# A change to a kernel

A Trainium2 kernel in raw Bass. Each change is traced through the code before it is run; then its result is given, and at the end why.

## The inputs

From the reference program:

~~~python
D_MODEL = 2048
BATCH = 1
SEQ = 256
DEPTH = 1
MLA_HEADS = 8
MLA_Q_RANK = 512
MLA_KV_RANK = 256
MLA_NOPE_DIM = 128
MLA_ROPE_DIM = 64
MLA_V_DIM = 128
MLA_QK_DIM = MLA_NOPE_DIM + MLA_ROPE_DIM
MLA_Q_BLOCK = 128
MOBA_HEADS = 8
MOBA_HEAD_DIM = 128
MOBA_BLOCK = 256
MOBA_TOPK = 3
MOBA_Q_CHUNK = 32
MLA_WIDTH = MLA_HEADS * MLA_V_DIM
MOBA_WIDTH = MOBA_HEADS * MOBA_HEAD_DIM
MIX_WIDTH = MLA_WIDTH + MOBA_WIDTH
IN_SPLITS = (MLA_Q_RANK, MLA_KV_RANK, MLA_ROPE_DIM, MOBA_WIDTH, MOBA_WIDTH, MOBA_WIDTH)
IN_PROJ_DIM = sum(IN_SPLITS)
FFN_DIM = 5632
ROPE_THETA = 10000.0
NORM_EPS = 1e-6
NEG_INF = -1e30
kernel_name = "hymba_mla_moba_macaron_block"
_drawn_inputs = setup_inputs
def setup_inputs(seed: int = 0) -> dict:
    key = jax.random.key(seed)
    ks = jax.random.split(key, 24)
    def w(k, fan_in, fan_out):
        return jax.random.normal(k, (DEPTH, fan_in, fan_out), jnp.float32) * fan_in ** -0.5
    def g(k, n):
        return 1.0 + 0.02 * jax.random.normal(k, (DEPTH, n), jnp.float32)
    return {
        "x": jax.random.normal(ks[0], (BATCH, SEQ, D_MODEL), jnp.float32),
        "ffn1_pre_g": g(ks[1], D_MODEL),
        "ffn1_w_gate": w(ks[2], D_MODEL, FFN_DIM),
        "ffn1_w_up": w(ks[3], D_MODEL, FFN_DIM),
        "ffn1_w_down": w(ks[4], FFN_DIM, D_MODEL),
        "ffn1_post_g": g(ks[5], D_MODEL),
        "mix_pre_g": g(ks[6], D_MODEL),
        "w_in": w(ks[7], D_MODEL, IN_PROJ_DIM),
        "mla_q_norm_g": g(ks[8], MLA_Q_RANK),
        "mla_kv_norm_g": g(ks[9], MLA_KV_RANK),
        "mla_w_uq": w(ks[10], MLA_Q_RANK, MLA_HEADS * MLA_QK_DIM),
        "mla_w_ukv": w(ks[11], MLA_KV_RANK, MLA_HEADS * (MLA_NOPE_DIM + MLA_V_DIM)),
        "mla_out_g": g(ks[12], MLA_WIDTH),
        "moba_out_g": g(ks[13], MOBA_WIDTH),
        "w_out": w(ks[14], MIX_WIDTH, D_MODEL),
        "mix_post_g": g(ks[15], D_MODEL),
        "ffn2_pre_g": g(ks[16], D_MODEL),
        "ffn2_w_gate": w(ks[17], D_MODEL, FFN_DIM),
        "ffn2_w_up": w(ks[18], D_MODEL, FFN_DIM),
        "ffn2_w_down": w(ks[19], FFN_DIM, D_MODEL),
        "ffn2_post_g": g(ks[20], D_MODEL),
    }
def setup_inputs(seed=0):
    import zlib
    import numpy as np
    out = dict(_drawn_inputs(seed))
    spreads = {}
    factors = {'ffn1_pre_g': 3.056,
     'ffn1_post_g': 4.423,
     'mla_q_norm_g': 6.387,
     'mla_kv_norm_g': 4.056,
     'mla_out_g': 22.667,
     'moba_out_g': 21.73,
     'mix_post_g': 10.629,
     'ffn2_pre_g': 19.875,
     'ffn2_post_g': 35.069}
    for name, (base, spread) in spreads.items():
        noise = np.random.default_rng([zlib.crc32(name.encode()), seed]).standard_normal(out[name].shape)
        drawn = base * np.exp(spread * noise) if base else spread * noise
        out[name] = __import__('jax').numpy.asarray(drawn.astype(out[name].dtype))
    for name, factor in factors.items():
        out[name] = (out[name] * factor).astype(out[name].dtype)
    return out
~~~

## The kernel

This version passes the check below. Parts that the changes do not touch are left out, as marked.

~~~python
from collections import namedtuple
from contextlib import ExitStack
import numpy as np
import concourse.bass as bass
from concourse import mybir
P = 128
TILES = 2
TOKENS = P * TILES
D = 2048
DC = D // P
FFN = 5632
FB = 256
N_FB = FFN // FB
FC = FFN // P
HEADS = 8
HD = 128
ROPE = 64
Q_RANK, KV_RANK = 512, 256
QC, KVC = Q_RANK // P, KV_RANK // P
BANK = 512
RAW = 4
PIECE = 2048
# ... lines 23 to 26 left out
UNITS = (N_FB - DENSE) // 2
PAIRS, D_PAIRS = 5, 3
W_CHUNKS, D_CHUNKS = 2 * PAIRS, 2 * D_PAIRS
PLAIN_CHUNKS = (DC - W_CHUNKS) // 2
OPERAND, D_OPERAND, PLAIN_WIDTH = PAIRS * BANK, D_PAIRS * BANK, PLAIN_CHUNKS * BANK
EPS = 1e-6
MASKED = -1e30
MOBA_SCALE = float(HD) ** -0.5
MLA_SCALE = float(HD + ROPE) ** -0.5
IN_BLOCKS, UQ_BLOCKS, UKV_BLOCKS, OUT_BLOCKS = 8, 4, 4, 4
LAT = KV_RANK + ROPE
UQ_WIDTH = 2 * (HD + ROPE)
GU1 = 0
DOWN1 = GU1 + 4 * N_FB
DP = 32
IN = DOWN1 + DP
UQ = IN + 4 * IN_BLOCKS
UKV = UQ + UQ_BLOCKS
OUT = UKV + UKV_BLOCKS
GU2 = OUT + 4 * OUT_BLOCKS
DOWN2 = GU2 + 4 * N_FB
PIECES = DOWN2 + DP
HALF = DP // 2
# ... lines 50 to 65 left out
G_ROWS = 4 * DC + QC + KVC
# ... lines 67 to 78 left out
def piece(first, i=0, step=0):
    return Piece(first + step * i, first % RAW, fills_before(first) + (step // RAW) * i, first % 2)
Unit = namedtuple("Unit", "u even")
FIRST, SECOND, LAST, TAIL = (Unit(n, n % 2 == 0) for n in (1, 2, UNITS, UNITS + 1))
# ... lines 83 to 89 left out
L_A, L_B, L_C, L_D = range(PLAIN)
# ... lines 91 to 105 left out
D_ORDER = (O_P1, O_P3, O_P2, O_P7, O_P5, O_P6, O_P4)
D_GROUPS = 4
D_STEPS = len(D_ORDER) * D_GROUPS
D_HALF = D_STEPS // 2
# ... lines 110 to 112 left out
DOWN_QUAD_AT = {R22: 0, R11: 1, R21: 2, R12: 3}
OP_RAW = {O_P1: R11, O_P3: R22, O_P7: R22, O_P6: R11, O_P5: R12, O_P2: R21, O_P4: R21}
DOWN_RAW = {O_P1: R11, O_P3: R22, O_P7: R22, O_P6: R11, O_P5: R12, O_P2: R21, O_P4: R21}
def build_layer(nc, x, xT_in, stream, paired, gains, post_gains, rope, out):
    ctx = ExitStack()
    with ctx:
        def sb(name, shape, dt=F32, stack=ctx):
            return stack.enter_context(nc.sbuf_tensor(name, shape, dt))
# ... lines 121 to 130 left out
        rows = sb("rows", [P, TILES, D])
        raw = sb("raw", [P, RAW + 1, PIECE])
        with ExitStack() as s:
            w_tail = sb("w_tail", [P, 4, PIECE], F32, s)
        w_hi = sb("w_hi", [P, 2, PIECE], F32R)
        w_lo = sb("w_lo", [P, 2, PIECE], F32R)
        with ExitStack() as s:
            act_hi = sb("act_hi", [P, DC, TOKENS], F32R, s)
            act_lo = sb("act_lo", [P, DC, TOKENS], F32R, s)
# ... lines 140 to 152 left out
        with ExitStack() as s:
            sb("first_hid", [P, 4, TOKENS], F32, s)
            ahead = sb("ahead", [P, RAW, PIECE], F32, s)
            a11_hi = sb("a11_hi", [P, PAIRS, P], F32R, s)
# ... lines 157 to 162 stand in the diff
        v1 = sb("v1", [P, TILES, HEADS * HD])
        heads = sb("heads", [P, TILES, D])
# ... lines 165 to 167 left out
        with ExitStack() as s:
            hid_split = sb("hid_split", [P, 2, 2, 2, TOKENS], F32R, s)
# ... lines 170 to 175 stand in the diff
        lat_hi = sb("lat_hi", [P, QC + KVC, TOKENS], F32R)
        lat_lo = sb("lat_lo", [P, QC + KVC, TOKENS], F32R)
        with ExitStack() as s:
# ... lines 179 to 213 left out
        ident = sb("ident", [P, P])
        mask = sb("mask", [P, 2 * P])
        gain = sb("gain", [P, G_ROWS])
# ... lines 217 to 222 left out
        banks = ctx.enter_context(nc.psum_tensor("banks", [P, 8, BANK], F32))
# ... lines 224 to 235 left out
        lo_ready = sem("lo_ready")
# ... lines 237 to 239 left out
        piece_used = sem("piece_used")
        tile0_done = sem("tile0_done")
        rows_ready = sem("rows_ready")
        quad_turned = sem("quad_turned")
        act_hi_ready = sem("act_hi_ready")
        act_ready = sem("act_ready")
# ... lines 246 to 249 left out
        taken = sem("taken")
# ... lines 251 to 277 left out
        hid_lo_ready = sem("hid_lo_ready")
        down_hi_ready = sem("down_hi_ready")
        down_lo_ready = sem("down_lo_ready")
# ... lines 281 to 284 left out
        side_ready = sem("side_ready")
        end_kept = sem("end_kept")
        end_step = sem("end_step")
        end_added = sem("end_added")
        y_scaled = sem("y_scaled")
# ... lines 290 to 306 left out
        def cut(t, slot, chunks, width):
            return t[:, slot, 0:chunks * width].rearrange("p (c n) -> p c n", c=chunks)
        def result(block, t):
            return banks[:, 2 * (block % 2) + t, :]
        def tile_of(t):
            return slice(t * P, (t + 1) * P)
        def quarter(k):
            return slice(k * BANK, (k + 1) * BANK)
        def down_banks(half, t):
            return ((6, 0), (2, 4))[half][t]
# ... lines 317 to 319 left out
        def act_split(turn, c):
# ... lines 321 to 326 stand in the diff
            return quads[:, QUAD_AT[q], :]
        def down_quad(q):
            at = DOWN_QUAD_AT[q] * D_OPERAND
# ... lines 330 to 386 left out
        def down_piece_of(stage, n):
            return Piece(stage + n, (4, 3)[n % 2], plain_fills(GU1 if stage == DOWN1 else GU2, TAIL, L_C) + n // 2,
                         n % 2)
# ... lines 390 to 429 left out
        def rs_of(job, t=TILES - 1):
# ... lines 431 to 433 left out
        def _(sp):
# ... lines 435 to 525 left out
            def load_down_stage(stage, gain_row_use):
# ... lines 527 to 531 left out
                for n in range(1, D_STEPS):
# ... lines 533 to 546 left out
                    last = group == D_GROUPS - 1
# ... lines 548 to 550 left out
                    elif op == O_P5 and not last:
                        sp.wait_ge(down_lo_ready, down_step(stage, n))
                        load_down_quad(stage, group + 1, R12)
                    elif op == O_P6 and not last:
                        sp.wait_ge(down_sum_ready, down_sum(stage, group, 4))
                        sp.wait_ge(down_lo_ready, down_step(stage, n))
                        load_down_quad(stage, group + 1, R11)
                    elif op == O_P4 and not last:
# ... lines 559 to 566 stand in the diff
                    sp.dma_start(raw[:, pc.slot, :], stream[pc.index, :, :]).then_inc(raw_landed[pc.slot], 16)
            def load_row_late(n, stage):
                sp.wait_ge(piece_used, stage)
                sp.dma_start(gain_row[:, :], post_gains[n, :].partition_broadcast(P)).then_inc(gain_row_landed, 16)
            def load_gain_row(n, uses):
                sp.wait_ge(y_scaled, uses)
                sp.dma_start(gain_row[:, :], post_gains[n, :].partition_broadcast(P)).then_inc(gain_row_landed, 16)
            sp.dma_start(raw[:, 0, 0:PIECE // 2], stream[0, :, 0:PIECE // 2]).then_inc(first_landed, 16)
# ... lines 575 to 672 left out
        @block.scalar
# ... lines 674 to 692 stand in the diff
                    act.wait_ge(squared, squares[0])
                nc.scalar.activation(scratch, of, ACT.Square, accum_out=sumsq[:, tile, col:col + 1])\
                  .then_inc(squared, 1)
                squares[0] += 1
            def gate(stage, b, parity):
                first, job = (B_GU1, R_PRE1) if stage == GU1 else (B_GU2, R_PRE2)
                if not (isinstance(b, int) and b == 0):
                    act.wait_ge(taken, 2 * first + 2 * b)
                for t in range(TILES):
                    nc.scalar.activation(silu[:, t, :], result(parity, t)[:, 0:FB], ACT.Silu,
                                         scale=rs[:, job, t:t + 1]).then_inc(silu_ready, 1)
            def plain_high(stage, v, k):
                if k == L_A and v.u is SECOND.u:
                    free = used(stage, FIRST, B_3)
# ... lines 707 to 822 left out
            def gate_up(stage, turn):
                if turn == 0:
# ... lines 825 to 835 left out
                    for half in range(2):
                        cols = slice(half * PIECE // 2, (half + 1) * PIECE // 2)
                        nc.scalar.activation(w_hi[:, 1, cols], raw[:, 1, cols], ACT.Copy)\
# ... lines 839 to 852 stand in the diff
                        act.wait_ge(rows_landed[t], 16)
                    square(rows[:, t, :], junk[:, :], t, 0)
# ... lines 855 to 857 left out
                act.wait_ge(rs_ready, rs_of(R_PRE1 if stage == GU1 else R_PRE2))
# ... lines 859 to 904 left out
            def side_high(stage, group, k):
# ... lines 906 to 910 left out
                if k == SIDE_SUMS:
                    act.wait_ge(side_summed, 3 * (D_GROUPS * down(stage) + group) + 3)
# ... lines 913 to 916 left out
            def keep_end(stage, half):
# ... lines 918 to 932 stand in the diff
                act.wait_ge(plain_landed[pc.split], 16 * (pc.fills + 1))
                for j in range(2):
                    cols = slice(j * D // 2, (j + 1) * D // 2)
                    nc.scalar.activation(w_hi[:, pc.split, cols], raw[:, pc.slot, cols], ACT.Copy)                      .then_inc(last_hi_ready, 1)
# ... lines 937 to 944 left out
            def down_proj(gu_stage, stage):
# ... lines 946 to 953 left out
                for n in range(1, D_STEPS + 1):
# ... lines 955 to 971 left out
                    elif op == O_P7 and group % 2:
                        keep_end(stage, half)
                    elif op == O_P4 and group < D_GROUPS - 1:
# ... lines 975 to 981 stand in the diff
                for t in range(TILES):
                    ins = nc.scalar.copy(qkT[:, bass.ds(4 * j, 4), tile_of(t)],
# ... lines 984 to 1001 left out
            def keep_k2(j):
                act.wait_ge(turned, T_UKV + j + 1)
                for t in range(TILES):
                    b = banks[:, 4 + t, :].rearrange("p (h n) -> p h n", h=4)
# ... lines 1006 to 1017 stand in the diff
                take_high(piece(IN + 5), 4 * LAT)
                take_high(piece(IN + 6), 4 * LAT)
                take_high(piece(IN + 7), 4 * LAT)
# ... lines 1021 to 1088 left out
            def attention():
                for u in range(2, 2 * HEADS + 2):
# ... lines 1091 to 1100 left out
                    if u in (HEADS + 6, HEADS + 7):
                        turn_high(2, 0, ((0, 1), (2, 3))[u - HEADS - 6])
                    if u == HEADS + 9:
# ... lines 1104 to 1116 stand in the diff
                take_high(piece(OUT + 3))
                turn_high(2, 3)
# ... lines 1119 to 1140 stand in the diff
            square_last()
        @block.vector
# ... lines 1143 to 1157 stand in the diff
            def multiply_hidden(stage, b, bank):
                turns, job, before = (T_GU1, R_PRE1, 0) if stage == GU1 else (T_GU2, R_PRE2, N_FB)
                if not (isinstance(b, int) and b == 0):
                    dve.wait_ge(turned, b + turns)
                for t in range(TILES):
                    dve.wait_ge(silu_ready, b * 2 + (2 * before + t + 1))
# ... lines 1164 to 1243 left out
            def spread_rs(stage):
                job = R_PRE1 if stage == GU1 else R_PRE2
# ... lines 1246 to 1249 left out
                nc.vector.reciprocal(inv[:, 0, :], rs[:, job, :]).then_inc(inv_ready, 1)
# ... lines 1251 to 1257 stand in the diff
                  .then_inc(norm_step, 1)
# ... lines 1259 to 1266 left out
            def sum_pairs(stage):
                def at(op):
# ... lines 1269 to 1278 left out
                nc.vector.tensor_tensor(sum_at(S2), sum_at(S4), at(A11), ALU.subtract).then_inc(norm_step, 1)
                dve.wait_ge(norm_step, 5 * ffn(stage) + 4)
                nc.vector.tensor_tensor(sum_at(S4), at(A12), sum_at(S2), ALU.add).then_inc(norm_step, 1)
# ... lines 1282 to 1285 left out
            def split_a11(stage):
# ... lines 1287 to 1311 stand in the diff
            def take_low_last(pc):
# ... lines 1313 to 1329 left out
                def add(t, k):
                    nc.vector.scalar_tensor_tensor(
                        out=rows[:, t, quarter(k)], in0=scaled[:, t, quarter(k)], scalar=rs[:, R_POST2, t:t + 1],
                        in1=rows[:, t, quarter(k)], op0=ALU.mult, op1=ALU.add).then_inc(rows_ready, 1)
# ... lines 1334 to 1387 left out
            def take_both_down(stage, n):
                take_low_down(down_piece_of(stage, n))
                hid_low_down(stage, down_piece_of(stage, n), n)
# ... lines 1391 to 1452 left out
            def end_third(stage, half):
# ... lines 1454 to 1457 left out
                dve.wait_ge(piece_used, stage + HALF * half + 14)
                end_add(down_banks(half, 1) + 1, 7)
                dve.wait_ge(down_used, down_step(stage, D_HALF * half + 13))
# ... lines 1461 to 1466 stand in the diff
                                        gain_row[:, cols], ALU.mult).then_inc(y_scaled, 1)
            def down_proj(gu_stage, stage, sums_before, gain_loads):
                dve.wait_ge(piece_used, used(gu_stage, LAST, O_P5))
# ... lines 1470 to 1476 left out
                for n in range(1, D_STEPS + 1):
                    half, i = (n - 1) // D_HALF, (n - 1) % D_HALF
# ... lines 1479 to 1487 stand in the diff
                    if n < D_STEPS:
# ... lines 1489 to 1491 left out
                    if i < D_HALF - 1:
                        hid_low_down(stage, pc, ahead)
# ... lines 1494 to 1499 stand in the diff
                        pass
                    elif op == O_P1:
# ... lines 1502 to 1731 left out
            def mix_out():
# ... lines 1733 to 1741 left out
                for n in range(1, OUT_BLOCKS):
                    take_low(piece(OUT + 4 * n))
                    take_low(piece(OUT + 4 * n + 1))
                    for t in range(TILES):
# ... lines 1746 to 1752 stand in the diff
                                        ALU.mult).then_inc(y_scaled, 1)
            for j in range(4):
# ... lines 1755 to 1758 left out
                nc.vector.tensor_tensor(w_lo[:, 0, quarter(j)], raw[:, 0, quarter(j)], w_hi[:, 0, quarter(j)],
                                        ALU.subtract).then_inc(chunk_lo_ready if j < 3 else lo_ready, 1)
                turn_low(0, 0, (j,))
            for half in range(2):
# ... lines 1763 to 1767 left out
                nc.vector.tensor_tensor(w_lo[:, 1, cols], raw[:, 1, cols], w_hi[:, 1, cols],
                                        ALU.subtract).then_inc(lo_ready if half else chunk_lo_ready, 1)
                turn_low(0, 1, (2 * half, 2 * half + 1))
            take_low(piece(GU1 + 2))
            turn_low(0, 2)
            take_low(piece(GU1 + 3))
# ... lines 1774 to 1780 stand in the diff
            attention()
# ... lines 1782 to 1787 left out
        def _(pe):
            def three_passes(out_ap, hi, lo, rhs_hi, rhs_lo, start, stop, chain=False):
                nc.tensor.matmul(out_ap, hi, rhs_hi, start=start, stop=False, skip_group_check=chain)
                nc.tensor.matmul(out_ap, hi, rhs_lo, start=False, stop=False, skip_group_check=chain)
# ... lines 1792 to 1803 stand in the diff
                        c = 4 * k + j
# ... lines 1805 to 1811 stand in the diff
                    pe.wait_ge(mix_lo_half, 1)
                elif early is None:
# ... lines 1814 to 1822 stand in the diff
                        pe.wait_ge(chunk_lo_ready, j + 1)
                    elif early == 0:
                        pe.wait_ge(lo_ready, 1)
                    elif early == 1 and j == 0:
                        pe.wait_ge(chunk_lo_ready, 4)
# ... lines 1828 to 1850 stand in the diff
                pe.wait_ge(lo_ready, made(stage, v, k))
                bank = FAR_BANK if k in (L_B, L_C) else near_bank(owner)
                chunk = W_CHUNKS if k in (L_D, L_B) else W_CHUNKS + PLAIN_CHUNKS
# ... lines 1854 to 1988 left out
            def down_product(gu_stage, stage, n):
# ... lines 1990 to 1998 left out
                for a in range(D_PAIRS):
                    hi, lo = side_act(op, a)
# ... lines 2001 to 2003 left out
            def down_proj(gu_stage, stage):
                blocks = B_GU1 if gu_stage == GU1 else B_GU2
                for half in range(2):
                    down_piece(stage, HALF * half, None if half else 2 * (blocks + N_FB))
# ... lines 2008 to 2021 stand in the diff
                    hi = hid_split[:, pc.split, 0, j, tile_of(t)]
                    lo = hid_split[:, pc.split, 1, j, tile_of(t)]
                    for lhs, rhs in ((hi, rhs_hi), (hi, rhs_lo), (lo, rhs_hi)):
                        mm = nc.tensor.matmul(banks[:, down_banks(1, t) + n, :], lhs, rhs[:, j, quarter(n)],
                                              start=False, stop=True, skip_group_check=True)
                    return mm
                pe.wait_ge(hid_lo_ready, 2 * DP - 1)
# ... lines 2029 to 2060 left out
            def mix_in():
                first_block(IN, B_IN, 1)
# ... lines 2063 to 2069 stand in the diff
                    if i == 1:
                        turn_latent(QC, KVC, 6, Q_RANK, 2 * B_IN + 4)
                        pe.wait_ge(pe_rows, 2)
                        for v in range(2):
                            for t in range(TILES):
                                at = v * TOKENS + t * P
# ... lines 2076 to 2168 left out
            def attention():
                for u in range(3, 2 * HEADS + 3):
# ... lines 2171 to 2177 left out
                    if u == HEADS + 5:
# ... lines 2179 to 2208 stand in the diff
                turn(2, 3)
                for i in range(2, 4):
                    out_piece(piece(OUT + i), i, 0, 2)
                for n in range(1, OUT_BLOCKS):
                    for i in range(4):
# ... lines 2214 to 2220 stand in the diff
            pe.wait_ge(consts_made, 1)
            gate_up(GU1, 0)
# ... lines 2223 to 2240 left out
        groups, cols, chunks, _, width = a.shape
# ... lines 2242 to 2244 left out
        rows, cols = m.shape
# ... lines 2246 to 2248 left out
        both = np.concatenate([gate, up], axis=4)
# ... lines 2250 to 2254 left out
        for half in range(2):
# ... lines 2256 to 2304 left out
~~~

## The check

Each version is built for the chip and then run in the instruction-level simulator with its race detector on. The run must end, and the outputs must be finite and agree with the reference within bounds. A version can fail by a data race, a semaphore race, a deadlock, NaN or inf, wrong values, a read of memory that it has not written, or a refusal by the build. The simulator fills memory that was never written with NaN and refuses most reads of bytes that still belong to an earlier tile.

## Change 1, to the kernel above

~~~diff
--- before.py
+++ after.py
@@ -157,6 +157,8 @@
             a11_lo = sb("a11_lo", [P, PAIRS, P], F32R, s)
             kept7 = sb("kept7", [P, BANK], F32, s)
         with ExitStack() as s:
+            spare = sb("spare", [P, 5, PIECE], F32R, s)
+        with ExitStack() as s:
             mix_hi = sb("mix_hi", [P, DC // 2, TOKENS], F32R, s)
             mix_lo = sb("mix_lo", [P, DC // 2, TOKENS], F32R, s)
         qkT = sb("qkT", [P, 2 * HEADS, TOKENS])
@@ -170,6 +172,8 @@
         with ExitStack() as s:
             op_hi1 = sb("op_hi1", [P, OPERAND], F32R, s)
             silu = sb("silu", [P, TILES, FB], F32, s)
+        with ExitStack() as s:
+            spare_hi = sb("spare_hi", [P, PIECE], F32R, s)
         with ExitStack() as s:
             sb("junk_at", [P, 2, 2, 2, TOKENS], F32, s)
             junk = sb("junk", [P, D], BF16, s)
@@ -321,6 +325,36 @@
             if turn == 2 and c < DC // 2:
                 return mix_hi[:, c, :], mix_lo[:, c, :]
             return act_hi[:, c, :], act_lo[:, c, :]
+        def split_of(pc):
+            at = pc.index if isinstance(pc.index, int) else None
+            if at in (IN, IN + 1):
+                return spare[:, 2 * (at - IN), :], spare[:, 2 * (at - IN) + 1, :]
+            if at == GU2 - 1:
+                return spare[:, 2, :], spare[:, 3, :]
+            if at == GU2 + 1:
+                return spare_hi[:, :], spare[:, 4, :]
+            slot = 1 if at == GU2 else pc.split
+            return w_hi[:, slot, :], w_lo[:, slot, :]
+        def cut_row(t, chunks, width):
+            return t[:, 0:chunks * width].rearrange("p (c n) -> p c n", c=chunks)
+        def split_free(pc):
+            free = {IN + 2: IN - 1, IN + 3: IN, GU2 - 1: OUT + 3, GU2: GU2 - 2, GU2 + 1: OUT + 3, GU2 + 2: GU2 - 1,
+                    GU2 + 3: GU2 + 1}
+            return free.get(pc.index, pc.index - 1) if isinstance(pc.index, int) else pc.index - 1
+        def act_count(turn, k, j, t=None):
+            first = {0: 0, 1: DC, 2: DC + 24, 3: 2 * DC + 24}[turn]
+            if turn in (0, 2):
+                return first + 4 * k + j + 1
+            if k < 2:
+                return first + 8 * (1 if t is None else t) + 4 * k + j + 1
+            return first + 16 + 4 * (k - 2) + j + 1
+        def quads_turned(turn, k, t=None):
+            first = {1: 0, 2: 6, 3: 10}[turn]
+            if turn == 2:
+                return first + k + 1
+            return first + (2 * t + k + 1 if k < 2 else 4 + k - 1)
+        def turned_tile(k, j):
+            return banks[:, 6 + k, tile_of(j)]
         def turned_chunk(turn, c):
             return xT[:, c, :] if turn == 0 else turn_at(turn, c // 4, c % 4)
         def quad_raw(q):
@@ -559,8 +593,10 @@
                         sp.wait_ge(down_lo_ready, down_step(stage, n))
                         load_down_quad(stage, group + 1, R21)
             def load_mix_first():
-                sp.wait_ge(down_lo_ready, D_STEPS)
+                sp.wait_ge(down_lo_ready, D_STEPS - 1)
                 for n in range(RAW):
+                    if n == 1:
+                        sp.wait_ge(down_lo_ready, D_STEPS)
                     if n == RAW - 1:
                         sp.wait_ge(lo_ready, IN)
                     pc = piece(IN + n)
@@ -674,19 +710,39 @@
         def _(act):
             def take_high(pc, width=PIECE):
                 act.wait_ge(raw_landed[pc.slot], 16 * (pc.fills + 1))
-                if not (isinstance(pc.index, int) and pc.index < 2):
-                    act.wait_ge(piece_used, pc.index - 1)
-                nc.scalar.activation(w_hi[:, pc.split, 0:width], raw[:, pc.slot, 0:width], ACT.Copy)\
+                if isinstance(pc.index, int) and pc.index in (IN, IN + 1):
+                    act.wait_ge(hid_lo_ready, DP - 2)
+                    act.wait_ge(side_ready, 3 * D_GROUPS)
+                elif not (isinstance(pc.index, int) and pc.index < 2):
+                    act.wait_ge(piece_used, split_free(pc))
+                nc.scalar.activation(split_of(pc)[0][:, 0:width], raw[:, pc.slot, 0:width], ACT.Copy)\
                   .then_inc(hi_ready, 1)
             def turn_high(turn, k, chunks=range(4)):
                 if turn == 0:
                     act.wait_ge(xT_landed[k], 16)
                 else:
-                    act.wait_ge(quad_turned, 4 * (turn - 1) + k + 1)
+                    act.wait_ge(quad_turned, quads_turned(turn, k))
                 for j in chunks:
                     c = 4 * k + j
                     nc.scalar.activation(act_split(turn, c)[0], turned_chunk(turn, c), ACT.Copy,
                                          scale=gain[:, DC * turn + c:DC * turn + c + 1]).then_inc(act_hi_ready, 1)
+            def turn_high_tile(turn, t, k):
+                act.wait_ge(quad_turned, quads_turned(turn, k, t))
+                for j in range(4):
+                    c = 4 * k + j
+                    nc.scalar.activation(act_hi[:, c, tile_of(t)], turned_tile(k, j), ACT.Copy,
+                                         scale=gain[:, DC * turn + c:DC * turn + c + 1]).then_inc(act_hi_ready, 1)
+            def border_high(first, turn, square_tile):
+                square_tile(0)
+                turn_high_tile(turn, 0, 0)
+                turn_high_tile(turn, 0, 1)
+                square_tile(1)
+                turn_high_tile(turn, 1, 0)
+                take_high(piece(first + 2))
+                turn_high_tile(turn, 1, 1)
+                turn_high(turn, 2)
+                take_high(piece(first + 3))
+                turn_high(turn, 3)
             squares = [0]
             def square(of, scratch, tile, col):
                 if squares[0]:
@@ -839,14 +895,11 @@
                           .then_inc(hi_ready if half else chunk_hi_ready, 1)
                         if half == 0:
                             turn_high(turn, 1, (0, 1))
-                else:
-                    turn_high(turn, 0)
-                turn_high(turn, 1, range(4) if turn else (2, 3))
-                take_high(piece(stage + 2))
-                turn_high(turn, 2)
-                take_high(piece(stage + 3))
-                turn_high(turn, 3)
-                if turn == 0:
+                    turn_high(turn, 1, (2, 3))
+                    take_high(piece(stage + 2))
+                    turn_high(turn, 2)
+                    take_high(piece(stage + 3))
+                    turn_high(turn, 3)
                     take_high(piece(stage + 4))
                 for t in range(TILES):
                     if turn == 0:
@@ -918,15 +971,14 @@
                 act.wait_ge(end_added, 4 * (2 * down(stage) + half))
                 act.wait_ge(down_used, down_step(stage, D_HALF * half + len(D_ORDER)))
                 nc.scalar.copy(end_part(1), banks[:, down_bank(D_HALF * half), :]).then_inc(end_kept, 1)
-            def square_down(stage, half):
+            def square_down(stage, half, t):
                 done = (half + 1) * HALF
-                for t in range(TILES):
-                    if t == 0:
-                        act.wait_ge(tile0_done, done + (DP + OUT_BLOCKS if stage == DOWN2 else 0))
-                    else:
-                        act.wait_ge(piece_used, stage + done)
-                    b = down_banks(half, t)
-                    square(banks[:, b:b + 2, :].rearrange("p b n -> p (b n)"), junk[:, 0:D // 2], t, half)
+                if t == 0:
+                    act.wait_ge(tile0_done, done + (DP + OUT_BLOCKS if stage == DOWN2 else 0))
+                else:
+                    act.wait_ge(piece_used, stage + done)
+                b = down_banks(half, t)
+                square(banks[:, b:b + 2, :].rearrange("p b n -> p (b n)"), junk[:, 0:D // 2], t, half)
             def take_high_last(pc):
                 act.wait_ge(piece_used, pc.index - 1)
                 nc.scalar.copy(hid_split[:, pc.split, 0], hidT[:, FC - 2:FC, :]).then_inc(last_hid_ready, 1)
@@ -975,7 +1027,8 @@
                         side_high(stage, group + 1, SIDE_A11)
                     if n == D_HALF:
                         take_pair_down(stage, HALF)
-                        square_down(stage, 0)
+                        for t in range(TILES):
+                            square_down(stage, 0, t)
                         take_pair_down(stage, HALF + 1)
             def keep_qk(j):
                 act.wait_ge(turned, T_QK + 1 + j)
@@ -1006,12 +1059,6 @@
                     ins = nc.scalar.copy(k2T[:, 2 * j:2 * j + 2, tile_of(t)], b[:, 0:2, :])
                 ins.then_inc(kept, 1)
             def mix_in():
-                turn_high(1, 0)
-                turn_high(1, 1)
-                take_high(piece(IN + 2))
-                turn_high(1, 2)
-                take_high(piece(IN + 3))
-                turn_high(1, 3)
                 for t in range(TILES):
                     square(rows[:, t, :], junk[:, :], t, 0)
                 take_high(piece(IN + 4), 4 * LAT)
@@ -1104,13 +1151,12 @@
                         turn_high(2, 1)
                 for t in range(TILES):
                     square_heads(1, t)
-            def square_out(n):
-                for t in range(TILES):
-                    if t == 0:
-                        act.wait_ge(tile0_done, DP + n + 1)
-                    else:
-                        act.wait_ge(piece_used, OUT + 4 * n + 4)
-                    square(result(n, t), junk[:, 0:BANK], t, n)
+            def square_out(n, t):
+                if t == 0:
+                    act.wait_ge(tile0_done, DP + n + 1)
+                else:
+                    act.wait_ge(piece_used, OUT + 4 * n + 4)
+                square(result(n, t), junk[:, 0:BANK], t, n)
             def mix_out():
                 take_high(piece(OUT + 2))
                 turn_high(2, 2)
@@ -1119,22 +1165,23 @@
                 for n in range(1, OUT_BLOCKS):
                     take_high(piece(OUT + 4 * n))
                     take_high(piece(OUT + 4 * n + 1))
-                    square_out(n - 1)
+                    for t in range(TILES):
+                        square_out(n - 1, t)
                     take_high(piece(OUT + 4 * n + 2))
                     take_high(piece(OUT + 4 * n + 3))
-                take_high(piece(GU2))
-                square_out(OUT_BLOCKS - 1)
-                take_high(piece(GU2 + 1))
             act.dma_start(gain[:, :], gains).then_inc(gains_landed, 16)
             gate_up(GU1, 0)
             down_proj(GU1, DOWN1)
             take_high(piece(IN))
-            square_down(DOWN1, 1)
             take_high(piece(IN + 1))
+            border_high(IN, 1, lambda t: square_down(DOWN1, 1, t))
             mix_in()
             latent_up()
             attention()
             mix_out()
+            take_high(piece(GU2))
+            take_high(piece(GU2 + 1))
+            border_high(GU2, 3, lambda t: square_out(OUT_BLOCKS - 1, t))
             gate_up(GU2, 3)
             down_proj(GU2, DOWN2)
             take_high_last(down_piece_of(DOWN2, DP - 1))
@@ -1143,15 +1190,24 @@
         def _(dve):
             def take_low(pc, width=PIECE):
                 dve.wait_ge(hi_ready, pc.index + 1)
-                nc.vector.tensor_tensor(w_lo[:, pc.split, 0:width], raw[:, pc.slot, 0:width],
-                                        w_hi[:, pc.split, 0:width], ALU.subtract).then_inc(lo_ready, 1)
+                hi, lo = split_of(pc)
+                nc.vector.tensor_tensor(lo[:, 0:width], raw[:, pc.slot, 0:width], hi[:, 0:width], ALU.subtract)\
+                  .then_inc(lo_ready, 1)
+            def turn_low_tile(turn, t, k):
+                dve.wait_ge(act_hi_ready, act_count(turn, k, 3, t))
+                for j in range(4):
+                    c = 4 * k + j
+                    nc.vector.scalar_tensor_tensor(
+                        out=act_lo[:, c, tile_of(t)], in0=turned_tile(k, j),
+                        scalar=gain[:, DC * turn + c:DC * turn + c + 1], in1=act_hi[:, c, tile_of(t)], op0=ALU.mult,
+                        op1=ALU.subtract).then_inc(act_ready, 1)
             def turn_low(turn, k, chunks=range(4)):
                 for j in chunks:
                     c = 4 * k + j
                     if turn == 0 and k == 0:
                         dve.wait_ge(act_hi_ready, j + 1)
                     elif j % 2 == 0:
-                        dve.wait_ge(act_hi_ready, DC * turn + c + 2)
+                        dve.wait_ge(act_hi_ready, act_count(turn, k, j) + 1)
                     nc.vector.scalar_tensor_tensor(
                         out=act_split(turn, c)[1], in0=turned_chunk(turn, c),
                         scalar=gain[:, DC * turn + c:DC * turn + c + 1], in1=act_split(turn, c)[0], op0=ALU.mult, op1=ALU.subtract).then_inc(act_ready, 1)
@@ -1251,7 +1307,7 @@
                 dve.wait_ge(inv_ready, 2 * ffn(stage) + 1)
                 nc.vector.tensor_scalar(inv[:, 1, :], inv[:, 0, :], -1.0, None, ALU.mult).then_inc(inv_ready, 1)
             def join_split(stage):
-                dve.wait_ge(act_ready, (0 if stage == GU1 else 3 * DC) + W_CHUNKS)
+                dve.wait_ge(act_ready, act_count(0 if stage == GU1 else 3, (W_CHUNKS - 1) // 4, (W_CHUNKS - 1) % 4))
                 nc.vector.tensor_tensor(normed[:, :, :, :].rearrange("p a o n -> p (a o n)"),
                                         act_hi[:, 0:W_CHUNKS, :].rearrange("p c n -> p (c n)"),
                                         act_lo[:, 0:W_CHUNKS, :].rearrange("p c n -> p (c n)"), ALU.add)\
@@ -1287,25 +1343,36 @@
                 dve.wait_ge(pair_hi_ready, 2 * ffn(stage) + 2)
                 nc.vector.tensor_tensor(a11_lo[:, :, :], normed[:, :, A11, :], a11_hi[:, :, :], ALU.subtract)\
                   .then_inc(pair_ready, 1)
-            def add_residual(job, turn, scale_last, following=None):
+            def add_residual(job, turn, scale_tile, following):
                 def add(k, t):
                     if k == 0:
-                        scale_last(t)
                         dve.wait_ge(rows_landed[t], 16 * 2)
                         dve.wait_ge(rs_ready, rs_of(job, t))
-                        dve.wait_ge(y_scaled, scaled_parts[job] - 1 + t)
+                    dve.wait_ge(y_scaled, scaled_parts[job] - 2 if k < 2 else scaled_parts[job] - 1 + t)
                     nc.vector.scalar_tensor_tensor(
                         out=rows[:, t, quarter(k)], in0=scaled[:, t, quarter(k)], scalar=rs[:, job, t:t + 1],
                         in1=rows[:, t, quarter(k)], op0=ALU.mult, op1=ALU.add).then_inc(rows_ready, 1)
-                for k in range(4):
-                    for t in range(TILES):
-                        add(k, t)
-                    if k >= 1:
-                        if k == 3:
-                            take_low(piece(following + 2))
-                        turn_low(turn, k - 1)
-                    if k == 1:
-                        take_low(piece(following + 1))
+                take_low(piece(following))
+                if turn == 3:
+                    take_low(piece(following + 1))
+                add(0, 0)
+                add(1, 0)
+                scale_tile(0)
+                turn_low_tile(turn, 0, 0)
+                if turn == 1:
+                    take_low(piece(following + 1))
+                turn_low_tile(turn, 0, 1)
+                add(0, 1)
+                add(1, 1)
+                turn_low_tile(turn, 1, 0)
+                scale_tile(1)
+                add(2, 0)
+                turn_low_tile(turn, 1, 1)
+                add(2, 1)
+                take_low(piece(following + 2))
+                turn_low(turn, 2)
+                add(3, 0)
+                add(3, 1)
                 take_low(piece(following + 3))
                 turn_low(turn, 3)
             scaled_parts = {R_POST1: 4, R_POST_MIX: 4 + 2 * OUT_BLOCKS}
@@ -1461,6 +1528,8 @@
                 end_add(down_banks(half, 1), 3)
             def scale_down(half, sums_before, t):
                 cols = slice(half * D // 2, (half + 1) * D // 2)
+                if half:
+                    dve.wait_ge(end_added, 8)
                 dve.wait_ge(squared, sums_before + t + 1)
                 b = down_banks(half, t)
                 nc.vector.tensor_tensor(scaled[:, t, cols], banks[:, b:b + 2, :].rearrange("p b n -> p (b n)"),
@@ -1479,9 +1548,10 @@
                     ahead = HALF * half + i + 2
                     pc = down_piece_of(stage, ahead)
                     last = stage == DOWN2 and ahead == DP - 1
-                    if not last:
+                    early = stage == DOWN1 and ahead == DP - 1
+                    if not last and not early:
                         take_low_down(pc)
-                    if i == D_HALF - 1 and not last:
+                    if i == D_HALF - 1 and not last and not early:
                         hid_low_down(stage, pc, ahead)
                     if i == D_HALF - 1 and half == 0:
                         side_low(stage, D_GROUPS // 2, SIDE_A11)
@@ -1494,6 +1564,8 @@
                     if i == D_HALF - 2:
                         if stage == DOWN2 and half:
                             take_low_last(down_piece_of(DOWN2, DP - 1))
+                        if stage == DOWN1 and half:
+                            take_both_down(stage, DP - 1)
                         end_third(stage, half)
                     group, op = down_group(n), D_ORDER[n % len(D_ORDER)]
                     if n == D_STEPS:
@@ -1746,7 +1818,6 @@
                         scale_out(n - 1, t)
                     take_low(piece(OUT + 4 * n + 2))
                     take_low(piece(OUT + 4 * n + 3))
-                take_low(piece(GU2))
             def scale_out(n, t):
                 dve.wait_ge(squared, 16 + 2 * n + t + 1)
                 nc.vector.tensor_tensor(scaled[:, t, quarter(n)], result(n, t), gain_row[:, quarter(n)],
@@ -1774,7 +1845,6 @@
             turn_low(0, 3)
             gate_up(GU1)
             down_proj(GU1, DOWN1, 2, 1)
-            take_low(piece(IN))
             add_residual(R_POST1, 1, lambda t: scale_down(1, 4, t), IN)
             mix_in()
             latent_up()
@@ -1792,12 +1862,12 @@
                 return nc.tensor.matmul(out_ap, lo, rhs_hi, start=False, stop=stop, skip_group_check=chain)
             def turn(n_turn, k):
                 source = heads if n_turn == 2 else rows
-                if n_turn != 2 and k >= 2:
-                    pe.wait_ge(act_ready, DC * n_turn + 4 * (k - 1))
+                if n_turn != 2 and k == 2:
+                    pe.wait_ge(act_ready, act_count(n_turn, 1, 3, 1))
                 if n_turn == 2 and k == 1:
                     pe.wait_ge(peaked, 2 * HEADS)
                 if n_turn == 2 and k == 3:
-                    pe.wait_ge(act_ready, DC * n_turn + 8)
+                    pe.wait_ge(act_ready, act_count(2, 1, 3))
                 for t in range(TILES):
                     pe.wait_ge(rows_ready, 8 * (n_turn - 1) + 2 * k + t + 1)
                     for j in range(4):
@@ -1805,7 +1875,15 @@
                         mm = nc.tensor.transpose(turn_at(n_turn, k, j)[:, tile_of(t)],
                                                  source[:, t, c * P:(c + 1) * P], ident[:, :])
                 mm.then_inc(quad_turned, 1)
-            def dense_piece(pc, i, blk, parity, width=BANK, n_turn=None):
+            def turn_tile(n_turn, t, k):
+                if t:
+                    pe.wait_ge(act_ready, act_count(n_turn, k, 3, 0))
+                pe.wait_ge(rows_ready, 8 * (n_turn - 1) + 2 * t + k + 1)
+                for j in range(4):
+                    c = 4 * k + j
+                    mm = nc.tensor.transpose(turned_tile(k, j), rows[:, t, c * P:(c + 1) * P], ident[:, :])
+                mm.then_inc(quad_turned, 1)
+            def dense_piece(pc, i, blk, parity, width=BANK, n_turn=None, middle=None):
                 early = pc.index if isinstance(pc.index, int) and pc.index < 2 else None
                 halves = isinstance(pc.index, int) and pc.index == IN + 8
                 if halves:
@@ -1814,9 +1892,11 @@
                     pe.wait_ge(lo_ready, pc.index + 1)
                 if i == 0 and not (isinstance(blk, int) and blk in (B_GU1, B_GU1 + 1)):
                     pe.wait_ge(taken, blk * 2 - 2)
-                rhs_hi, rhs_lo = cut(w_hi, pc.split, 4, width), cut(w_lo, pc.split, 4, width)
+                rhs_hi, rhs_lo = (cut_row(w, 4, width) for w in split_of(pc))
                 for j in range(4):
                     c = 4 * i + j
+                    if j == 2 and middle is not None:
+                        turn(*middle)
                     if halves and j == 2:
                         pe.wait_ge(lo_ready, pc.index + 1)
                     if early == 0 and j < 3:
@@ -1828,23 +1908,39 @@
                     elif early == 1 and j == 2:
                         pe.wait_ge(lo_ready, 2)
                     if n_turn is not None:
-                        pe.wait_ge(act_ready, DC * n_turn + c + 1)
+                        pe.wait_ge(act_ready, act_count(n_turn, i, j))
                     for t in range(TILES):
                         mm = three_passes(result(parity, t)[:, 0:width], act_hi[:, c, tile_of(t)],
                                           act_lo[:, c, tile_of(t)], rhs_hi[:, j, :], rhs_lo[:, j, :],
                                           start=(c == 0), stop=(c == DC - 1))
                 mm.then_inc(piece_used, 1)
+            def tile_product(pc, i, parity, t, n_turn, js):
+                rhs_hi, rhs_lo = (cut_row(w, 4, BANK) for w in split_of(pc))
+                for j in js:
+                    c = 4 * i + j
+                    pe.wait_ge(act_ready, act_count(n_turn, i, j, t))
+                    mm = three_passes(result(parity, t), act_hi[:, c, tile_of(t)], act_lo[:, c, tile_of(t)],
+                                      rhs_hi[:, j, :], rhs_lo[:, j, :], start=(c == 0), stop=False)
+                return mm
             def first_block(at, blk, n_turn):
                 if n_turn:
-                    turn(n_turn, 0)
-                    turn(n_turn, 1)
-                dense_piece(piece(at), 0, blk, 0, BANK, n_turn)
-                if n_turn:
+                    pe.wait_ge(lo_ready, at + 1)
+                    pe.wait_ge(taken, blk * 2 - 2)
+                    tile_product(piece(at), 0, 0, 0, n_turn, range(4))
+                    pe.wait_ge(lo_ready, at + 2)
+                    tile_product(piece(at + 1), 1, 0, 0, n_turn, range(3))
+                    turn_tile(n_turn, 1, 0)
+                    tile_product(piece(at + 1), 1, 0, 0, n_turn, (3,))
+                    tile_product(piece(at), 0, 0, 1, n_turn, (0, 1))
+                    turn_tile(n_turn, 1, 1)
+                    tile_product(piece(at), 0, 0, 1, n_turn, (2, 3)).then_inc(piece_used, 1)
+                    tile_product(piece(at + 1), 1, 0, 1, n_turn, range(3))
                     turn(n_turn, 2)
-                dense_piece(piece(at + 1), 1, blk, 0, BANK, n_turn)
-                if n_turn:
-                    turn(n_turn, 3)
-                dense_piece(piece(at + 2), 2, blk, 0, BANK, n_turn)
+                    tile_product(piece(at + 1), 1, 0, 1, n_turn, (3,)).then_inc(piece_used, 1)
+                    dense_piece(piece(at + 2), 2, blk, 0, BANK, n_turn, (n_turn, 3))
+                else:
+                    for i in range(3):
+                        dense_piece(piece(at + i), i, blk, 0, BANK, n_turn)
                 dense_piece(piece(at + 3), 3, blk, 0, BANK, n_turn)
             def plain_product(stage, v, k, owner):
                 turn = plain_turn(k)
@@ -2008,14 +2104,41 @@
                     for i in range(D_HALF):
                         down_product(gu_stage, stage, D_HALF * half + i)
                         n = HALF * half + i + 1
-                        if not (stage == DOWN2 and n == DP - 2):
+                        if n != DP - 2:
                             down_piece(stage, n)
                         if half == 0 and i == 0:
                             turn_hidden(gu_stage, N_FB - 1)
-                    if not (stage == DOWN2 and half):
+                    if not half:
                         down_piece(stage, HALF * half + HALF - 1)
+                if stage == DOWN1:
+                    border_pieces()
                 if stage == DOWN2:
                     last_pieces(down_piece_of(stage, DP - 2), down_piece_of(stage, DP - 1))
+            def border_pieces():
+                def passes(n, t, js):
+                    pc = down_piece_of(DOWN1, n)
+                    rhs_hi, rhs_lo = cut(w_hi, pc.split, 2, D // 2), cut(w_lo, pc.split, 2, D // 2)
+                    for j in js:
+                        hi = hid_split[:, pc.split, 0, j, tile_of(t)]
+                        lo = hid_split[:, pc.split, 1, j, tile_of(t)]
+                        for lhs, rhs in ((hi, rhs_hi), (hi, rhs_lo), (lo, rhs_hi)):
+                            for k in range(2):
+                                mm = nc.tensor.matmul(banks[:, down_banks(1, t) + k, :], lhs, rhs[:, j, quarter(k)],
+                                                      start=False, stop=True, skip_group_check=True)
+                    return mm
+                pe.wait_ge(hid_lo_ready, DP - 1)
+                pe.wait_ge(lo_ready, DOWN1 + DP - 1)
+                pe.wait_ge(end_added, 6)
+                passes(DP - 2, 0, range(2)).then_inc(tile0_done, 1)
+                pe.wait_ge(hid_lo_ready, DP)
+                pe.wait_ge(lo_ready, DOWN1 + DP)
+                passes(DP - 1, 0, range(2)).then_inc(tile0_done, 1)
+                pe.wait_ge(end_added, 8)
+                passes(DP - 2, 1, range(2)).then_inc(piece_used, 1)
+                passes(DP - 1, 1, (0,))
+                turn_tile(1, 0, 0)
+                turn_tile(1, 0, 1)
+                passes(DP - 1, 1, (1,)).then_inc(piece_used, 1)
             def last_pieces(before, last):
                 def passes(pc, t, n, j):
                     rhs_hi, rhs_lo = cut(w_hi, pc.split, 2, D // 2), cut(w_lo, pc.split, 2, D // 2)
@@ -2063,7 +2186,7 @@
                 for i in range(4):
                     dense_piece(piece(IN + 4 + i), i, B_IN + 1, 1, LAT)
                     if i == 1:
-                        pe.wait_ge(act_ready, 2 * DC)
+                        pe.wait_ge(act_ready, act_count(1, 3, 3))
                         turn_latent(0, QC, 4, 0, 2 * B_IN + 2).then_inc(turned, 1)
                 for i in range(4):
                     dense_piece(piece(IN + 8 + i), i, B_IN + 2, 0)
@@ -2179,30 +2302,49 @@
                         turn(2, 0)
                     if u == HEADS + 8:
                         turn(2, 1)
+            def out_chunk(pc, i, n, j, t):
+                rhs_hi, rhs_lo = (cut_row(w, 4, BANK) for w in split_of(pc))
+                c = 4 * i + j
+                hi, lo = act_split(2, c)
+                return three_passes(result(n, t), hi[:, tile_of(t)], lo[:, tile_of(t)],
+                                    rhs_hi[:, j, :], rhs_lo[:, j, :], start=(c == 0), stop=(c == DC - 1))
             def out_piece(pc, i, n, n_turn=None):
                 pe.wait_ge(lo_ready, pc.index + 1)
-                rhs_hi, rhs_lo = cut(w_hi, pc.split, 4, BANK), cut(w_lo, pc.split, 4, BANK)
-                def chunk(j, t):
-                    c = 4 * i + j
-                    hi, lo = act_split(2, c)
-                    return three_passes(result(n, t), hi[:, tile_of(t)], lo[:, tile_of(t)],
-                                        rhs_hi[:, j, :], rhs_lo[:, j, :], start=(c == 0), stop=(c == DC - 1))
                 if i < 3:
                     for j in range(4):
                         if n_turn is not None:
-                            pe.wait_ge(act_ready, DC * n_turn + 4 * i + j + 1)
+                            pe.wait_ge(act_ready, act_count(2, i, j))
                         for t in range(TILES):
-                            mm = chunk(j, t)
+                            mm = out_chunk(pc, i, n, j, t)
                     mm.then_inc(piece_used, 1)
                 else:
                     if n_turn is not None:
-                        pe.wait_ge(act_ready, DC * (n_turn + 1))
+                        pe.wait_ge(act_ready, act_count(2, 3, 3))
                     for t in range(TILES):
                         for j in range(4):
-                            mm = chunk(j, t)
+                            mm = out_chunk(pc, i, n, j, t)
                         mm.then_inc(piece_used if t else tile0_done, 1)
+            def out_border():
+                n = OUT_BLOCKS - 1
+                before, last = piece(GU2 - 2), piece(GU2 - 1)
+                pe.wait_ge(lo_ready, before.index + 1)
+                for j in range(4):
+                    out_chunk(before, 2, n, j, 0)
+                pe.wait_ge(lo_ready, last.index + 1)
+                for j in range(4):
+                    mm = out_chunk(last, 3, n, j, 0)
+                mm.then_inc(tile0_done, 1)
+                for j in range(4):
+                    mm = out_chunk(before, 2, n, j, 1)
+                mm.then_inc(piece_used, 1)
+                for j in range(4):
+                    if j == 2:
+                        turn_tile(3, 0, 0)
+                        turn_tile(3, 0, 1)
+                    mm = out_chunk(last, 3, n, j, 1)
+                mm.then_inc(piece_used, 1)
             def mix_out():
-                pe.wait_ge(act_ready, 2 * DC + 4)
+                pe.wait_ge(act_ready, act_count(2, 0, 3))
                 out_piece(piece(OUT), 0, 0)
                 turn(2, 2)
                 out_piece(piece(OUT + 1), 1, 0, 2)
@@ -2214,7 +2356,9 @@
                         if i == 0 and n >= 2:
                             pe.wait_ge(squared, 16 + 2 * (n - 1))
                             pe.wait_ge(y_scaled, 4 + 2 * (n - 1))
-                        out_piece(piece(OUT + 4 * n + i), i, n)
+                        if n < OUT_BLOCKS - 1 or i < 2:
+                            out_piece(piece(OUT + 4 * n + i), i, n)
+                out_border()
             pe.wait_ge(mask_cleared, 1)
             for _ in range(WARM):
                 nc.tensor.matmul(banks[:, 5, 0:P], mask[:, 0:P], mask[:, 0:P], start=True, stop=True)
~~~

### Trace

1. Diff, in order.
 - Buffers: `spare` (5×2048 F32R) and `spare_hi` (2048 F32R), each in its own closed stack.
 - Helpers: `split_of`, `split_free`, `act_count`, `quads_turned`, `turned_tile` (banks 6, 7).
 - SP: IN is loaded at `down_lo_ready` 27, the other three at 28.
 - ACT: `take_high`, `turn_high_tile`, `border_high`, per-tile squares.
 - DVE: `take_low`, `turn_low_tile`, a reordered `add_residual`, an `end_added` wait, and the last DOWN1 low moved to `i == D_HALF - 2`.
 - PE: `turn_tile`, `tile_product`, `first_block`, `border_pieces`, `out_border`.

2. Space under `spare`. It holds 5×8192 = 40960 bytes. After its stack closes, `mix_hi` (8192), `mix_lo` (8192), `qkT` (16384) and `v1` (8192) lie on the same bytes, 40960 in all, so `heads` is untouched. Slots 0 and 1 are the mix pair, 2 and 3 `qkT`, 4 `v1`. The earlier stack put `first_hid` at 0..4096, `ahead` at 4096..36864 and `a11_hi` from 36864 there too. `spare_hi` takes 8192 bytes at `hid_split`'s base. `junk` starts at 8192 behind `junk_at`, so the squares do not hit it.

3. Can IN and IN+1 overwrite hidden data? `first_hid` suggests that `hidT` starts at this base; its declaration is left out. On that reading chunk c is at 1024c, and spare covers chunks 0..39. Pieces DP-2 and DP-1 read chunks 40..43, as `hidT[:, FC - 2:FC, :]` fits. The writer waits for `hid_lo_ready, DP - 2` (30 pieces) and `side_ready, 3 * D_GROUPS` (12), which cover the plain and Strassen reads below chunk 40.

4. Raw slot 0. Quads are 1536 wide: R22 at 0, R11 at 1536, R21 at 3072. The last operation, P4, uses R21, which starts beyond slot 0's 2048 elements. Loading IN after 27 lows is therefore possible; slots 1 and 2 wait for 28, and slot 3 for `lo_ready, IN`, since piece 31 is in slot 3.

5. Weight slots. IN=120.
 - IN+2, split 0, waits `piece_used` 119, so piece 118 (DP-2) is done. IN+3 waits 120, so 119 is done. IN+4 waits 123, so 122 is done.
 - GU2 is forced to slot 1 and waits GU2-2, so GU2-3 is done.
 - GU2+2 waits GU2-1 (GU2-2 done), and GU2+3 waits GU2+1 (GU2 done).
 - GU2-1 and GU2+1 wait OUT+3: PE has finished attention, so `qkT` and `v1` have no later PE reader.

6. Counters. Turn 1 makes `quad_turned` 1,2 (tile 0), 3,4 (tile 1), 5, 6; turn 2 makes 7..10; turn 3 begins at 11. `quads_turned` has bases 0, 6, 10. `act_count` for turn 1 ends its quads at 20, 24, 28, 32, 36, 40; turn 2 ends at 56 and turn 3 starts there. The ACT and DVE orders are t0k0, t0k1, t1k0, t1k1, k2, k3, matching. `rows_ready` comes as 1,2 (tile 0), 3,4 (tile 1), 5,6, 7,8; `turn_tile` asks `2 * t + k + 1` and `turn` asks 5..8.

7. DOWN1's end: deadlock? DVE at n=27 now takes piece 31's low. ACT's high for 31 needs piece 29, which PE issues after product 26, so PE has no need of product 27 first. ACT's inner lines are left out, but DOWN2 takes its last low at the same DVE point from `take_high_last`, which follows ACT's whole `down_proj`; ACT's loop thus needs nothing from DVE after that point there. PE skips 30 and 31, then `border_pieces` waits hid 31, end 6; hid 32; end 8. `tile0_done` reaches 32 before tile 1 is finished, so `square_down(...,0)` reads banks 2,3 while PE writes 4,5.

8. Border cycle, turn 1. ACT squares tile 0; DVE adds quarters 0 and 1 (`y_scaled` 2 suffices, from half 0). PE transposes these into banks 6 and 7 and then finishes piece 31. ACT splits both, then squares tile 1, whose `piece_used` is met by that finish. DVE's `add(0, 1)` waits for tile 1's rs. The rs producer is left out; `rs_of(job, t)` is a per-tile count, and no printed line makes tile 0 wait for tile 1.

9. Continuing, PE waits `act_ready` 20 before overwriting bank 6 and 24 before bank 7. Products on tile 1's first two chunks need 25 and 26, which precede quad 4. `turn(1, 2)` needs 32 and rows 5,6; DVE supplies these before `turn_low(turn, 2)`. `turn(1, 3)` in the middle of piece IN+2 needs 7,8, which follow `turn_low(turn, 2)`; that needs only quad 5. ACT's IN+3 high waits `piece_used` 120, so it needs piece IN-1, already counted. No cycle appears.

10. PSUM. Results are in banks 0 and 1 for first blocks; half 1 of DOWN1 holds 2..5. Could a turn into 4,5 precede the scale of tile 1? `scale_tile(1)` stands before `add(2, 0)` on DVE, and PE's turn waits for the latter. The Trainium skill states that VectorE's queue is strict FIFO and that the next operation waits for the pipe to empty when held; `add(2, 1)` also waits `y_scaled` 4. Tile 0's first write into 4,5, in `turn(1, 3)`, is behind that wait too, since PE has waited for `rows_ready` 6 in `turn(1, 2)`. ACT reads bank 7 while DVE reads 6: separate banks, the rule the skill states for collisions.

11. The OUT border. `out_border` gives `tile0_done` 36 and two `piece_used`, for a total of 16 pieces. DVE begins with lows of GU2 and GU2+1; their highs need only GU2-2 and OUT+3, met before the border. `add` for k<2 asks 12-2=10, which means blocks 0..2 are scaled, so banks 0,1 are free for GU2. `scale_out(3)` follows and 11, 12 gate k=2. The same order as step 8 runs.

12. GU2 aliases. GU2+1's low in slot 4 begins at 32768; `ahead` ends at 36864, so their last 4096 bytes coincide until PE finishes GU2+1. The SP lines that load `ahead` for GU2, and the lines writing `op_hi1` over `spare_hi`, are left out; neither proves a conflict. Dense takes such as GU2+4 wait `piece_used` GU2+3, past that use.

13. Operands. `cut_row` gives [P,4,512] or [P,4,320] from a 2048 row. The transposes put 128 columns at a time in one 512-column bank. DVE reads one PSUM input per instruction. Each is legal by the printed rules.

14. Weighing: no printed line yields a fault. The riskiest access is IN's high written into `spare` over live hidden bytes, closed by `act.wait_ge(hid_lo_ready, DP - 2)` with the `side_ready` wait. The residual doubt is the unseen `ahead` load in GU2. The forecast is a pass.

Verdict before the run: it passes the check (chance of passing: 73 in 100).

### Result

The version passed the check. It also gave the right result on a Trainium2 chip.

## Why change 1 passed

A near version failed with a data race:

~~~text
PsumBankConflict: PSUM bank conflict (core 0): DVE READ(banks) and the earlier Activation READ(banks) both use PSUM bank 6, partitions 0-31, and nothing orders them: the earlier instruction is Activation instruction #348 and engine DVE is only synchronized with Activation instructions through #345.
Prior Instruction I-2022 : ACT Activation out=[dt.float32r@act_hi_set+768:[[4096, 128], [1, 128]]] in=[dt.float32@banks_set+3456:[[4096, 128], [1, 128]], 0, dt.float32@gain_set+19:[[70, 128], [1, 1]], 0] func=ActivationFunctionType.Copy  update:S[act_hi_ready]++1
[cut]
~~~

From that version to this one:

~~~diff
--- before.py
+++ after.py
@@ -158,5 +158,5 @@
             kept7 = sb("kept7", [P, BANK], F32, s)
         with ExitStack() as s:
-            spare = sb("spare", [P, 2, 2, PIECE], F32R, s)
+            spare = sb("spare", [P, 5, PIECE], F32R, s)
         with ExitStack() as s:
             mix_hi = sb("mix_hi", [P, DC // 2, TOKENS], F32R, s)
@@ -175,6 +175,4 @@
         with ExitStack() as s:
             spare_hi = sb("spare_hi", [P, PIECE], F32R, s)
-            sb("spare_gap", [P, PIECE // 2], F32, s)
-            spare_lo = sb("spare_lo", [P, PIECE], F32R, s)
         with ExitStack() as s:
             sb("junk_at", [P, 2, 2, 2, TOKENS], F32, s)
@@ -331,9 +329,9 @@
             at = pc.index if isinstance(pc.index, int) else None
             if at in (IN, IN + 1):
-                return spare[:, at - IN, 0, :], spare[:, at - IN, 1, :]
+                return spare[:, 2 * (at - IN), :], spare[:, 2 * (at - IN) + 1, :]
             if at == GU2 - 1:
-                return spare[:, 1, 0, :], spare[:, 1, 1, :]
+                return spare[:, 2, :], spare[:, 3, :]
             if at == GU2 + 1:
-                return spare_hi[:, :], spare_lo[:, :]
+                return spare_hi[:, :], spare[:, 4, :]
             slot = 1 if at == GU2 else pc.split
             return w_hi[:, slot, :], w_lo[:, slot, :]
@@ -1197,7 +1195,7 @@
                   .then_inc(lo_ready, 1)
             def turn_low_tile(turn, t, k):
+                dve.wait_ge(act_hi_ready, act_count(turn, k, 3, t))
                 for j in range(4):
                     c = 4 * k + j
-                    dve.wait_ge(act_hi_ready, act_count(turn, k, j, t))
                     nc.vector.scalar_tensor_tensor(
                         out=act_lo[:, c, tile_of(t)], in0=turned_tile(k, j),
~~~

The easiest place to break is the new per-tile turn. `turned_tile` puts four chunks in one bank, `banks[:, 6 + k, tile_of(j)]`. ACT splits them in `turn_high_tile`, then DVE reads them in `turn_low_tile`.

The line that keeps them apart is `dve.wait_ge(act_hi_ready, act_count(turn, k, 3, t))`, placed before the loop. No DVE read of the bank starts until all four ACT reads have completed.

The near version waited inside the loop for chunk j only. Its message fits: `gain_set+19` is 16 + 3, `act_hi_set+768` is chunk 3, and `banks_set+3456` is 6·512 + 384. So the prior read is turn 1, tile 0, chunk 3 of bank 6. DVE was synchronized only through #345, three earlier, so the DVE read was likely chunk 0.

Disjoint columns do not help. The Trainium skill says that any two of TensorE, ScalarE and VectorE collide on one bank and quadrant, reads against reads included; the message applies the same rule.

On the other side, PE's next transposes into the bank wait for `act_ready`, 20 or 24. ACT's tile 1 reads wait for `quad_turned`. ACT's move on to bank 7 while DVE reads bank 6 touches another bank.

The trace in hindsight. The forecast was right, but the trace did not examine the pair that broke the near version: step 10 compares only "ACT reads bank 7 while DVE reads 6". The wait for chunk 3 is never quoted.

Step 2 is false: "Slots 0 and 1 are the mix pair, 2 and 3 `qkT`, 4 `v1`" and "`heads` is untouched". The mix stack closes before `qkT`, so `qkT` shares bytes 0 to 16384 with it. `v1` is slot 2 and `heads` is slots 3 and 4. Step 5 inherits this; the wait on OUT+3 also covers `turn(2, 3)`, which precedes OUT+2.

Step 12 is false in "their last 4096 bytes": the overlap is slot 4's first 4096.

Steps 3, 7, 8 and 12 rested partly on left-out lines. The pass settles those doubts for the simulator.

To carry over. When several chunks that two engines read are packed into one PSUM bank, check that the second engine waits for the first engine's last read of that bank, not only for the chunk it needs.
